# A change to a kernel

A Trainium2 kernel in raw Bass. Each change is traced through the code before it is run; then its result is given, and at the end why.

## The inputs

From the reference program:

~~~python
D_MODEL = 1024
BATCH = 1
SEQ = 1024
DEPTH = 2
GRID_W = 64
CTX_LEN = 256
N_EVEN = (DEPTH + 1) // 2
N_ODD = DEPTH // 2
RET_HEADS = 4
RET_DK = 128
RET_DV = 128
RET_CHUNK = 128
CONV_CH = D_MODEL // 2
CONV_WIDTH = 31
MLA_HEADS = 8
MLA_Q_LORA = D_MODEL // 2
MLA_KV_LORA = D_MODEL // 4
MLA_NOPE = 128
MLA_ROPE = 64
MLA_V = 128
MLA_QK = MLA_NOPE + MLA_ROPE
ATTN_BLOCK = 128
N_EXPERTS = 16
EC_CAPACITY_FACTOR = 2
EXPERT_FF = 1024
ROPE_BASE = 10000.0
EPS = 1e-6
A_QK = RET_HEADS * RET_DK
A_V = RET_HEADS * RET_DV
EVEN_SPLIT = (A_QK, 2 * A_QK, 2 * A_QK + A_V, 2 * A_QK + 2 * A_V, 2 * A_QK + 3 * A_V, 2 * A_QK + 3 * A_V + CONV_CH)
EVEN_IN = 2 * A_QK + 3 * A_V + 2 * CONV_CH
EVEN_MIX = A_V + CONV_CH
ODD_SPLIT = (MLA_Q_LORA, MLA_Q_LORA + MLA_KV_LORA)
ODD_IN = MLA_Q_LORA + MLA_KV_LORA + MLA_ROPE
ODD_MIX = MLA_HEADS * MLA_V
kernel_name = "hybrid_retention_conv_mla_ecmoe_dit"
~~~

The reference program's inputs, by name, type and shape:

~~~text
x: float32 [1, 1024, 1024]
c: float32 [1, 1024]
ctx: float32 [1, 256, 1024]
c_ctx: float32 [1024]
mod_w: float32 [2, 1024, 6144]
mod_b: float32 [2, 6144]
norm1_g: float32 [2, 1024]
norm2_g: float32 [2, 1024]
ev_w_in: float32 [1, 1024, 3584]
ret_decay_f: float32 [1, 4]
ret_decay_b: float32 [1, 4]
ret_gn_g: float32 [1, 512]
conv_w: float32 [1, 31, 512]
conv_b: float32 [1, 512]
conv_ln_g: float32 [1, 512]
conv_ln_b: float32 [1, 512]
ev_w_out: float32 [1, 1024, 1024]
od_w_in: float32 [1, 1024, 832]
mla_q_a_g: float32 [1, 512]
mla_kv_a_g: float32 [1, 256]
mla_w_uq: float32 [1, 512, 1536]
mla_w_ukv: float32 [1, 256, 2048]
mla_qk_g_q: float32 [1, 192]
mla_qk_g_k: float32 [1, 192]
od_w_out: float32 [1, 1024, 1024]
router_w: float32 [2, 1024, 16]
moe_w_gate: float32 [2, 16, 1024, 1024]
moe_w_up: float32 [2, 16, 1024, 1024]
moe_w_down: float32 [2, 16, 1024, 1024]
~~~

## The kernel

This version passes the check below. Parts that the changes do not touch are left out, as marked.

~~~python
from contextlib import ExitStack
import concourse.bass as bass
from concourse import mybir
F32 = mybir.dt.float32
F32R = mybir.dt.float32r
U32 = mybir.dt.uint32
ALU = mybir.AluOpType
ACT = mybir.ActivationFunctionType
AX = mybir.AxisListType
P = 128
D = 1024
KD = D // P
SEQ = 1024
CTX = 256
XT = SEQ // P
CT = CTX // P
NT = XT + CT
TOK = SEQ + CTX
HALF = D // 2
# ... lines 20 to 24 left out
HEADS = 4
# ... lines 26 to 28 left out
UX0 = PADT
UC0 = SEQ + 2 * PADT
UW = TOK + 3 * PADT
# ... lines 32 to 39 stand in the diff
QKD = NOPE + ROPE
QL = 512
KVL = 256
KEYT = NT
NE = 16
FF = 1024
FB = FF // P
CAPX = 2 * SEQ // NE
CAPC = 2 * CTX // NE
PW = KD * 256
PIECE = KD * 512
PIECES = 6
HALVES = 2 * PIECES
RING = 4
ORDER = [(i, b) for i in range(4) for b in range(2)] + [(4, 0), (5, 0), (4, 1), (5, 1)]
TAKEN = [2, 4, 6, 8, 11, 12]
WOUT = KD * D
class Signals:
# ... lines 58 to 63 left out
    def pair(self, name):
        return [self(name + "0"), self(name + "1")]
# ... lines 66 to 68 left out
def tiles_of(nc, st, stage):
    def tile(name, shape, dt=F32):
        return st.enter_context(nc.sbuf_tensor(stage + "_" + name, shape, dt))
# ... lines 72 to 80 left out
def rows(dram, t, n=P):
    return dram[bass.ds(t * P, n), :]
# ... lines 83 to 107 left out
def transpose_tile(nc, g, bank, src, blocks=range(KD)):
    for n, k in enumerate(blocks):
        last = nc.tensor.transpose(g.psum[:, bank + n // 4, (n % 4) * P:(n % 4 + 1) * P],
                                   src[:, k * P:(k + 1) * P], g.ident[:, :])
# ... lines 112 to 117 left out
def per_head(col, width, n=HEADS):
# ... lines 119 to 133 left out
class Front:
    STEPS = EVC * NT
    MODS = 40
    def __init__(self):
        order = [(2 * c + b, "w", 10 * (c - 1) + (8 if c == 1 and b == 0 else 3 if b == 0 else 9))
                 for c in range(1, EVC) for b in range(2)]
        order += [(j, "mod", NT + j) for j in range(self.MODS)]
        order.sort(key=lambda p: (p[2], p[1] == "mod"))
# ... lines 142 to 144 left out
        for n, kind, s in order:
# ... lines 146 to 152 left out
def is_ctx(s):
    return s % NT >= XT
# ... lines 155 to 161 stand in the diff
        sem = Signals(nc, "fr")
        f = Front()
        at = nc.sbuf_base
        arena = tile("arena", [P, 2 * NT * D])
        assert nc.sbuf_base == at + 8 * NT * D
# ... lines 167 to 174 left out
        qk, rp, turned_to = ([work[:, (2 * m + b) * HALF:(2 * m + b + 1) * HALF] for b in range(2)] for m in range(3))
        tmp = work[:, 6 * HALF:7 * HALF]
        cs = [work[:, 7 * HALF + b * 2 * HD:7 * HALF + (b + 1) * 2 * HD] for b in range(2)]
        yf = conv.y[:, :, :].rearrange("p j n -> p (j n)")
        uf = conv.u[:, :, :].rearrange("p j n -> p (j n)")
# ... lines 180 to 185 stand in the diff
        ssq, ms, rstd = ([tile(f"{n}{b}", [P, 1]) for b in range(2)] for n in ("ssq", "ms", "rstd"))
        g0_in = [sem(f"g0_in{k}") for k in range(KD)]
        raw_in, x_in, cs_in = sem.pair("raw_in"), sem.pair("x_in"), sem.pair("cs_in")
        qk_out, rp_out, turned_out = sem.pair("qk_out"), sem.pair("rp_out"), sem.pair("turned_out")
# ... lines 190 to 194 left out
        squared, rstd_set, scaled, h_set = sem("squared"), sem("rstd_set"), sem("scaled"), sem("h_set")
        h_turned, hh_set, hl_set = sem("h_turned"), sem("hh_set"), sem("hl_set")
        hi_set, lo_set, half_free = sem("hi_set"), sem("lo_set"), sem("half_free")
# ... lines 198 to 204 stand in the diff
        def chunk(s):
            return s // NT
# ... lines 207 to 209 left out
            return 2 + s % 3
        def before(steps, s):
# ... lines 212 to 218 stand in the diff
                def load_x(t):
                    if t >= 2:
                        sp.wait_ge(scaled, t)
                    sp.dma_start(x[t % 2], rows(io["tok"], t)).then_inc(x_in[t % 2], 16)
# ... lines 223 to 230 left out
                def load_raw(i):
# ... lines 232 to 240 left out
                    else:
                        src = rows(io["mod_w"], KD + n)
                    sp.dma_start(raw[i % 2][:, :], src).then_inc(raw_in[i % 2], 16)
                def load_cs(s):
# ... lines 245 to 247 left out
                    sp.dma_start(cs[s % 2], rows(io["rope_ret"], s % NT)).then_inc(cs_in[s % 2], 16)
                def store(src, part, s, done):
                    for r in record(s % NT):
# ... lines 251 to 256 stand in the diff
                sp.wait_ge(c_zero, 2)
                load_bias(0)
# ... lines 259 to 270 left out
                for s in range(f.STEPS + 3):
# ... lines 272 to 278 left out
                    if s - 1 in RAW_STORES:
                        c = chunk(s - 1)
                        sp.wait_ge(evac, s - 2 * NT)
                        store(qk[(s - 1) % 2], {3: R_K, 4: R_V, 5: R_GF, 6: R_GB}[c], s - 1, qk_out[(s - 1) % 2])
                    if s - 2 in RP_STORES:
                        sp.wait_ge(rope, ropes(s - 2))
                        store(rp[s % 2], R_K, s - 2, rp_out[s % 2])
# ... lines 286 to 291 stand in the diff
                        n = (s - NT) // 8
                        store_mod(n)
                        if n < 5:
                            load_bias(n + 1)
                for b in range(2):
                    sp.wait_ge(qk_out[b], stored(RAW_STORES, f.STEPS - 2 + b))
# ... lines 298 to 303 stand in the diff
                nc.gpsimd.memset(sc[:, :, :], 0.0).then_inc(c_zero, 1)
                nc.gpsimd.memset(bias[:, :], 0.0).then_inc(c_zero, 1)
                nc.gpsimd.memset(g.mhalf[:, :], -0.5).then_inc(g.mhalf_set, 1)
                for j in range(4):
                    for lo, hi in ((0, UX0), (UX0 + SEQ, UC0), (UC0 + CTX, UW)):
                        nc.gpsimd.memset(conv.u[:, j, lo:hi], 0.0).then_inc(pads, 1)
# ... lines 310 to 319 left out
            def _(pe):
# ... lines 321 to 327 left out
                def turn_h(t):
                    pe.wait_ge(h_set, t + 2)
                    pe.wait_ge(hl_set, t + 1)
                    transpose_tile(nc, g, 0, h[t % 2]).then_inc(h_turned, 1)
                def products(s, b):
                    c, t = divmod(s, NT)
                    m = 2 * c + b
                    order = [(k, n) for k in range(4) for n in range(3)]
                    if s == 0:
                        order = [(k, n) for n in (0, 2, 1) for k in range(4)]
# ... lines 338 to 353 left out
                    for i, (k, n) in enumerate(order):
# ... lines 355 to 361 left out
                    elif t == NT - 1:
                        last.then_inc(half_free, 1)
# ... lines 364 to 369 stand in the diff
                    elif is_ctx(s):
                        pe.wait_ge(evac, s - 2 * NT + 1)
# ... lines 372 to 375 left out
                    transpose_tile(nc, g, 5 + s % 2, src, blocks).then_inc(turned, 1)
# ... lines 377 to 391 left out
                for n in range(2):
                    pe.wait_ge(h_set, n + 1)
# ... lines 394 to 407 left out
            def _(act):
# ... lines 409 to 428 left out
                def evacuate(s):
# ... lines 430 to 439 left out
                    if last in QK:
                        if is_ctx(last):
                            act.wait_ge(turned, last + 1)
# ... lines 443 to 447 left out
                    if c == 3:
                        nc.scalar.activation(dst, src, ACT.Copy, scale=HD ** -0.5).then_inc(evac, 1)
                    elif c < 5:
# ... lines 451 to 456 stand in the diff
                        c, t = divmod(s, NT)
                        c0 = UC0 + P * (t - XT) if t >= XT else UX0 + P * t
                        nc.scalar.copy(conv.u[:, 2 * c:2 * c + 2, c0:c0 + P],
                                       g.psum[:, 5 + s % 2, 0:256].rearrange("p (j n) -> p j n", j=2)).then_inc(turn_copied, 1)
                    else:
                        if s - 2 in QK:
                            act.wait_ge(turned_out[s % 2], stored(QK, s - 2))
                        nc.scalar.copy(turned_to[s % 2], g.psum[:, 5 + s % 2, :]).then_inc(turn_copied, 1)
# ... lines 465 to 470 stand in the diff
                for n in range(2):
                    act.wait_ge(spread, 3 + 2 * n)
# ... lines 473 to 480 left out
                for s in range(f.STEPS + 1):
                    if s + 2 < NT:
# ... lines 483 to 488 stand in the diff
                        high_h(s + 1)
                    for m in f.weights_at.get(s, ()):
                        high_w(m)
            @block.vector
            def _(dve):
                def first_half(n):
# ... lines 495 to 505 left out
                    nc.vector.tensor_tensor(h[0][:, c], h[0][:, c], brow[0][:, c], ALU.add).then_inc(h_set, 1)
                def first_low(n):
                    dve.wait_ge(hh_set, n + 1)
                    nc.vector.tensor_tensor(hl[0][:, 4 * n:4 * n + 4, :], g.psum[:, n, :].rearrange("p (k n) -> p k n", n=P),
                                            hh[0][:, 4 * n:4 * n + 4, :].bitcast(F32), ALU.subtract).then_inc(hl_set, 1)
# ... lines 511 to 513 left out
                def scale(t):
# ... lines 515 to 524 left out
                    nc.vector.tensor_tensor(h[b], h[b], brow[m], ALU.add).then_inc(h_set, 1)
                def low_h(t):
                    dve.wait_ge(hh_set, t + 2)
                    nc.vector.tensor_tensor(hl[t][:, :, :], g.psum[:, 0:2, :].rearrange("p a (k n) -> p (a k) n", n=P),
                                            hh[t][:, :, :].bitcast(F32), ALU.subtract).then_inc(hl_set, 1)
                def low_w(m):
                    b, _ = f.arrived("w", m)
                    dve.wait_ge(hi_set, m + 1)
                    nc.vector.tensor_tensor(wlo[m % 3][:, :, :], slot(b), whi[m % 3][:, :, :].bitcast(F32),
                                            ALU.subtract).then_inc(lo_set, 1)
                def gate_u(s):
                    dve.wait_ge(sig_set, s + 1)
                    if s >= 2:
                        dve.wait_ge(turned, s - 1)
# ... lines 539 to 547 left out
                def rotate(s):
# ... lines 549 to 552 left out
                    if last is not None:
                        dve.wait_ge(turned, last + 1)
# ... lines 555 to 558 left out
                    c = cs[b][:, 0:w].unsqueeze(1).to_broadcast([P, HEADS, w])
# ... lines 560 to 564 left out
                    for n in range(2):
                        nc.vector.tensor_tensor(tv[:, :, :, n, :], sv[:, :, :, 1 - n, :],
                                                sn[:, :, n, :].unsqueeze(1).to_broadcast([P, HEADS, 2, seg]),
                                                ALU.mult).then_inc(rope, 1)
# ... lines 569 to 574 stand in the diff
                    if n == 0:
                        dve.wait_ge(turn_copied, NT * (pair + 1))
                    w = taps[:, j * TAPS + tap:j * TAPS + tap + 1]
                    us = conv.u[:, j, tap:tap + YW]
                    if tap == 0:
                        nc.vector.tensor_scalar(conv.y[:, j, :], us, w, tapb[:, j:j + 1], ALU.mult,
                                                ALU.add).then_inc(conv_set[j], 1)
                    else:
# ... lines 583 to 588 stand in the diff
                first_low(0)
                first_low(1)
                low_w(0)
                scale(1)
                low_w(1)
                low_h(1)
                scale(2)
# ... lines 596 to 599 left out
                for s in range(f.STEPS + 1):
                    if 1 <= s <= 2 * NT:
                        gate_u(s - 1)
                    if 0 < s and s + 2 < NT:
                        scale(s + 2)
# ... lines 605 to 607 left out
                        modulated((s - NT) // 8)
                    for m in f.weights_at.get(s, ()):
# ... lines 610 to 615 stand in the diff
                                convolve(done)
                                done += 1
                assert done == 4 * TAPS
# ... lines 619 to 621 left out
def retention(nc, io, g, conv):
    with ExitStack() as st:
        tile = tiles_of(nc, st, "re")
        sem = Signals(nc, "re")
        dirs = range(2)
        TREC = 4 * HALF
        order = [[XT, XT + 1] + list(range(XT)), [XT + 1, XT] + list(reversed(range(XT)))]
        slots = [8, 9, 3, 4, 0, 7, 1, 6, 2, 5]
        assert 4 * TREC == WOUT
        rec = {t: g.ring[:, n * TREC:(n + 1) * TREC] for n, t in enumerate(slots)}
        carve = Carve(g.ring, NT * TREC)
# ... lines 633 to 645 stand in the diff
        ln = tile("ln", [P, 8])
# ... lines 647 to 659 stand in the diff
            sem("c_" + n) for n in ("cut", "turned", "stat", "root", "shift", "normed", "back", "done"))
        def second(i):
            return i == 1 or i >= 2 + XT // 2
# ... lines 663 to 666 left out
        with nc.Block() as block:
            @block.sync
            def _(sp):
                def load_rec(t):
                    sp.dma_start(rec[t], rows(io["rec_d"], t + CT)[:, 0:TREC]).then_inc(rec_in[t], 16)
                def load_gate(d, i):
                    if i >= 2:
                        sp.wait_ge(gated[d], i - 1)
# ... lines 675 to 691 stand in the diff
                sp.dma_start(g.router[:, :], io["router_w"][0]).then_inc(g.wout_in, 16)
                for i in range(NT):
                    sp.wait_ge(c_done, i + 1)
                    sp.dma_start(rows(io["mix_d"], i)[:, HALF:D], mixc[i % 2][:, :]).then_inc(mixc_out[i % 2], 16)
                    if i == 2:
                        for d in dirs:
                            sp.wait_ge(out_sum[d], 2)
                        load_wout(0)
                    if i == 7:
                        for d in dirs:
                            sp.wait_ge(out_sum[d], 7)
# ... lines 703 to 708 stand in the diff
                            t = order[d][i - 1]
                            sp.wait_ge(added[d], seconds(i - 1))
                            sp.dma_start(rows(io["mix_d"], t)[:, 0:HALF], total[t]).then_inc(total_out, 16)
                for d in dirs:
                    t = order[d][NT - 1]
                    sp.wait_ge(added[d], seconds(NT - 1))
                    sp.dma_start(rows(io["mix_d"], t)[:, 0:HALF], total[t]).then_inc(total_out, 16)
# ... lines 716 to 719 left out
            def _(pe):
                def scores(i, d):
                    r = rec[order[d][i]]
                    pe.wait_ge(rec_in[order[d][i]], 16)
                    if i:
                        pe.wait_ge(masked[d], i)
                    for h in range(HEADS):
                        last = nc.tensor.matmul(g.psum[:, d, h * P:(h + 1) * P], hs(r, h, R_KT * HALF),
                                                hs(r, h, R_QT * HALF), start=True, stop=True)
                    last.then_inc(scored[d], 1)
                def keys_values(i, d):
                    pe.wait_ge(kz_set[d], i + 1)
                    pe.wait_ge(state_set[d], i + 1)
                    for h in range(HEADS):
                        last = nc.tensor.matmul(g.psum[:, 2 + d, h * P:(h + 1) * P], hs(kz[d], h),
                                                hs(rec[order[d][i]], h, R_V * HALF), start=True, stop=True)
                    last.then_inc(kv_sum[d], 1)
# ... lines 737 to 743 stand in the diff
                    for h in range(HEADS):
                        o = g.psum[:, 4 + d, h * P:(h + 1) * P]
                        nc.tensor.matmul(o, hs(sm[d][b], h), hs(rec[order[d][i]], h, R_V * HALF), start=True, stop=False)
                        last = nc.tensor.matmul(o, hs(qx[d][b], h), hs(state[d][b], h), start=False, stop=True)
                    last.then_inc(out_sum[d], 1)
                for d in dirs:
                    scores(0, d)
                for i in range(NT):
                    if i + 1 < NT:
                        for d in dirs:
# ... lines 754 to 758 left out
                    if i + 1 < NT:
                        for d in dirs:
                            keys_values(i, d)
                    for d in dirs:
                        outputs(i, d)
                    pe.wait_ge(c_normed, i + 1)
                    if i:
                        pe.wait_ge(c_done, i)
# ... lines 767 to 782 stand in the diff
                for d in dirs:
                    m = table[:, (1 + 2 * d) * P:(2 + 2 * d) * P].unsqueeze(1).to_broadcast([P, HEADS, P])
                    nc.vector.tensor_tensor(heads_view(intra[d][:, :]), heads_view(intra[d][:, :]), m,
                                            ALU.mult).then_inc(tables_made, 1)
                dve.wait_ge(tables_made, 3)
                def mask(i, d):
                    b = i % 2
                    dve.wait_ge(scored[d], i + 1)
# ... lines 791 to 798 stand in the diff
                        dve.wait_ge(out_sum[d], i)
                    dve.wait_ge(state_set[d], i + 1)
                    for h in range(HEADS):
                        c = slice(h * P, (h + 1) * P)
                        last = nc.vector.scalar_tensor_tensor(state[d][(i + 1) % 2][:, c], state[d][i % 2][:, c],
                                                              decay[:, d * HEADS + h:d * HEADS + h + 1],
                                                              g.psum[:, 2 + d, c], ALU.mult, ALU.add)
                    last.then_inc(state_set[d], 1)
                def moments(i, d):
                    dve.wait_ge(out_sum[d], i + 1)
                    if i:
                        dve.wait_ge(root[d], 2 * i - 1)
                        dve.wait_ge(shift[d], i)
                    for h in range(HEADS):
                        nc.vector.bn_stats(stats[d][:, h, :], g.psum[:, 4 + d, h * P:(h + 1) * P]).then_inc(stat[d], 1)
                    dve.wait_ge(stat[d], 2 * HEADS * i + HEADS)
                    for h in range(HEADS):
                        nc.vector.bn_aggr(mv[d][:, h, :], stats[d][:, h, :]).then_inc(stat[d], 1)
                def shifted(i, d):
                    dve.wait_ge(root[d], 2 * i + 2)
                    if i:
                        dve.wait_ge(normed[d], i)
                    nc.vector.scalar_tensor_tensor(nm[d][:, :], mv[d][:, :, 0], -1.0, rs[d][:, :],
                                                   ALU.mult, ALU.mult).then_inc(shift[d], 1)
# ... lines 823 to 849 left out
                for d in dirs:
                    dve.wait_ge(shift[d], NT)
                    dve.wait_ge(state_set[d], NT)
                dve.wait_ge(c_shift, NT)
            @block.gpsimd
            def _(pool):
                def decayed_keys(i, d):
                    pool.wait_ge(rec_in[order[d][i]], 16)
                    if i:
                        pool.wait_ge(kv_sum[d], i)
                    nc.gpsimd.tensor_tensor(heads_view(kz[d][:, :]),
                                            heads_view(rec[order[d][i]][:, R_K * HALF:(R_K + 1) * HALF]),
                                            per_head(zeta[:, d * HEADS:(d + 1) * HEADS], HD), ALU.mult).then_inc(kz_set[d], 1)
                def gated_output(i, d):
                    b, t = i % 2, order[d][i]
                    pool.wait_ge(normed[d], i + 1)
                    pool.wait_ge(gate_in[d][b], 16 * (i // 2 + 1))
                    if not second(i):
                        nc.gpsimd.tensor_tensor(total[t], xh[d][:, :], gate[d][b], ALU.mult).then_inc(gated[d], 1)
                        return
                    nc.gpsimd.tensor_tensor(xh[d][:, :], xh[d][:, :], gate[d][b], ALU.mult).then_inc(gated[d], 1)
                    pool.wait_ge(gated[d], i + 1)
                    met = order[1 - d].index(t)
                    pool.wait_ge(gated[1 - d], met + 1)
                    nc.gpsimd.tensor_tensor(total[t], total[t], xh[d][:, :], ALU.add).then_inc(added[d], 1)
                def roots(i, d):
                    pool.wait_ge(stat[d], 2 * HEADS * (i + 1))
                    if i:
                        pool.wait_ge(root[d], 2 * i)
                    nc.gpsimd.tensor_scalar(ve[d][:, :], mv[d][:, :, 1], EPS, None, ALU.add).then_inc(root[d], 1)
                    pool.wait_ge(root[d], 2 * i + 1)
# ... lines 881 to 887 stand in the diff
                    if i:
                        gated_output(i - 1, 0)
# ... lines 890 to 897 left out
                    if i + 2 < NT:
                        for d in dirs:
# ... lines 900 to 902 left out
                    for d in dirs:
                        roots(i, d)
                for d in dirs:
# ... lines 906 to 926 stand in the diff
                        act.wait_ge(c_turned, i)
                    c0 = P * i if i < XT else YC0 + P * (i - XT)
                    nc.scalar.copy(ys[:, :].rearrange("p (j n) -> p j n", j=4), conv.y[:, :, c0:c0 + P]).then_inc(c_cut, 1)
                def normalise(i, d):
                    act.wait_ge(shift[d], i + 1)
                    if i:
                        act.wait_ge(gated[d], i)
                        if second(i - 1):
                            act.wait_ge(added[d], seconds(i - 1))
# ... lines 936 to 939 left out
                    last.then_inc(normed[d], 1)
                cut(0)
                for i in range(NT):
# ... lines 943 to 947 left out
                    nc.scalar.activation(yn[:, :], g.psum[:, 6, :], ACT.Identity, bias=cnm[:, 0:1],
                                         scale=crs[:, 0:1]).then_inc(c_normed, 1)
# ... lines 950 to 962 left out
def mixer_out(nc, io, g, layer):
# ... lines 964 to 968 left out
    with ExitStack() as st:
        tile = tiles_of(nc, st, f"mo{layer}")
        sem = Signals(nc, f"mo{layer}")
        carve = Carve(g.ring, WOUT)
# ... lines 973 to 985 left out
        shift = [tile(f"shift{s}", [P, NE]) for s in range(streams)]
        gain_in, a_made = sem("gain_in"), sem("a_made")
        x_in, mix_in, r_in = sem.pair("x_in"), sem.pair("mix_in"), sem.pair("r_in")
        x_out, h_out = sem.pair("x_out"), sem.pair("h_out")
# ... lines 990 to 996 left out
        squared, root = sem("squared"), sem("root")
        scaled, h_set = sem("scaled"), sem("h_set")
# ... lines 999 to 1017 left out
        with nc.Block(no_gpsimd_drain=True) as block:
            @block.sync
            def _(sp):
# ... lines 1021 to 1025 left out
                def load_mix(a):
                    b = a.b
                    if even:
# ... lines 1029 to 1031 left out
                        sp.dma_start(ret[b], rows(io["mix_d"], a.t)[:, 0:HALF]).then_inc(r_in[b], 16)
                    sp.wait_ge(split, a.t + 1)
                    settle(sp, g)
                    if even:
                        sp.dma_start(mix[b][:, HALF:D], rows(io["mix_d"], a.t)[:, HALF:D]).then_inc(mix_in[b], 16)
                    else:
                        sp.dma_start(mix[b], rows(io["mix_d"], a.t)).then_inc(mix_in[b], 16)
                def load_x(a):
# ... lines 1040 to 1044 left out
                    sp.dma_start(x[a.b], rows(src, a.t)).then_inc(x_in[a.b], 16)
                def step(a):
# ... lines 1047 to 1050 left out
                    sp.dma_start(rows(res, a.t), x[a.b]).then_inc(x_out[a.b], 16)
# ... lines 1052 to 1300 left out
            def _(act):
# ... lines 1302 to 1304 left out
                def high_w(n, c):
                    if even and n < 2:
                        for k in range(2 * n, 2 * n + 2):
                            last = nc.scalar.activation(wh[:, k, :], g.ring[:, k * D:(k + 1) * D], ACT.Copy,
                                                        scale=gn[:, k:k + 1])
# ... lines 1310 to 1415 left out
        self.nc, self.io, self.g, self.layer, self.ctx = nc, io, g, layer, layer == 0
# ... lines 1417 to 1419 left out
        self.both = tile("both", [P, 2, 64])
# ... lines 1421 to 1423 left out
        self.found, self.rank_set, self.turned, self.chosen, self.tabled, self.off_in = (
            sem(n) for n in ("found", "rank_set", "turned", "chosen", "tabled", "off_in"))
# ... lines 1426 to 1431 left out
        nc, g, ctx, val, idx, rank, both = self.nc, self.g, self.ctx, self.val, self.idx, self.rank, self.both
# ... lines 1433 to 1447 left out
        for m, table in enumerate((idx, val)):
# ... lines 1449 to 1496 left out
def experts(nc, io, g, layer):
# ... lines 1498 to 1500 left out
    with ExitStack() as st:
        tile = tiles_of(nc, st, f"ex{layer}")
        sem = Signals(nc, f"ex{layer}")
        whi = [tile(f"whi{n}", [P, 4, BANK], F32R) for n in range(RING)]
        wlo = [tile(f"wlo{n}", [P, 4, BANK], F32R) for n in range(RING)]
        carve = Carve(g.ring, PIECES * PIECE)
        xs, ys, h, grow = (carve(D) for n in range(4))
        xh, xl = (tile(n, [P, KD, CAPX], F32R) for n in ("xh", "xl"))
# ... lines 1509 to 1513 left out
        sil_set, h_set = sem("sil_set"), sem("h_set")
# ... lines 1515 to 1528 left out
        with nc.Block(no_gpsimd_drain=True) as block:
# ... lines 1530 to 1741 left out
            def _(dve):
# ... lines 1743 to 1748 left out
                def gated(e, i):
# ... lines 1750 to 1820 left out
class Heads:
    LAG = 2
    OF_HEAD = XT + NT
    ORDER = [0, 1, 8, 2, 9, 3, 4, 5, 6, 7]
# ... lines 1825 to 1829 left out
        self.steps = [(kind, 0, t) for t in self.ORDER for kind in "kq" if kind == "k" or t < XT]
# ... lines 1831 to 1852 left out
    def tile(self, slot):
        n = slot - KEYT
        return n if 0 <= n < self.BATCHES * KEYT else None
# ... lines 1856 to 1864 left out
def latent_attention(nc, io, g):
# ... lines 1866 to 1869 left out
    with ExitStack() as st:
        tile = tiles_of(nc, st, "la")
        sem = Signals(nc, "la")
# ... lines 1873 to 1930 left out
        squared, rstd_set, scaled, h_set = sem("squared"), sem("rstd_set"), sem("scaled"), sem("h_set")
        h_turned, hh_set, hl_set = sem("h_turned"), sem("hh_set"), sem("hl_set")
        q_sum, kv_sum, latq_out, latkv_out = sem("q_sum"), sem("kv_sum"), sem("latq_out"), sem("latkv_out")
# ... lines 1934 to 1940 left out
        scored, max_raw, max_set, exp_set, inv_set, normed = (sem(n) for n in (
            "scored", "max_raw", "max_set", "exp_set", "inv_set", "normed"))
        turned, ph_set, pl_set, summed, o_set = (sem(n) for n in ("turned", "ph_set", "pl_set", "summed", "o_set"))
        o_out = sem.pair("o_out")
        order = hd.ORDER
# ... lines 1946 to 1951 left out
        def turned_to(s):
# ... lines 1953 to 1966 left out
        with nc.Block() as block:
# ... lines 1968 to 2023 left out
            def _(pe):
# ... lines 2025 to 2085 left out
                def turn(tile):
# ... lines 2087 to 2089 left out
                    free = tile if turn_bank(tile) == turn_bank(tile - 1) else tile - 1
# ... lines 2091 to 2153 left out
            def _(act):
# ... lines 2155 to 2222 left out
                def exponents(m):
# ... lines 2224 to 2229 left out
                    nc.scalar.activation(prob[m % 8], scores(m), ACT.Exp, bias=nmax[:, 0:1],
                                         scale=hrq[m // XT % 2][:, m % XT:m % XT + 1],
# ... lines 2232 to 2290 left out
            def _(dve):
# ... lines 2292 to 2295 left out
                def scale(p):
# ... lines 2297 to 2424 left out
            def _(pool):
                def low_w(k):
                    pool.wait_ge(wh_set, k + 1)
                    nc.gpsimd.tensor_tensor(wil[:, k, :], raw_w[:, k, :], wih[:, k, :].bitcast(F32),
                                            ALU.subtract).then_inc(wlp_set, 1)
                def root(p):
# ... lines 2431 to 2526 left out
class Shared:
    def __init__(self, nc, st):
        self.nc = nc
        def tile(name, shape, dt=F32):
            return st.enter_context(nc.sbuf_tensor(name, shape, dt))
# ... lines 2532 to 2534 left out
        self.psum = st.enter_context(nc.psum_tensor("psum", [P, 8, BANK], F32))
# ... lines 2536 to 2550 left out
        self.idx_s = tile("idx_s", [P, NE], U32)
class Conv:
# ... lines 2553 to 2558 stand in the diff
        with ExitStack() as inner:
            conv = Conv(nc, inner)
            front(nc, io, g, conv)
            g.after_front()
            retention(nc, io, g, conv)
# ... lines 2564 to 2573 left out
def lay_out(inputs, np):
# ... lines 2575 to 2597 left out
    table = np.concatenate([np.maximum(i - j, 0), i >= j, np.maximum(j - i, 0), j >= i,
# ... lines 2599 to 2637 left out
    arrays, io = {}, {}
    for name, value in lay_out(inputs, np).items():
        arrays["in_" + name] = np.ascontiguousarray(value)
        io[name] = nc.dram_tensor("in_" + name, value.shape, F32, kind="ExternalInput").ap()
    for name, shape in _SCRATCH.items():
        io[name] = nc.dram_tensor(name, shape, F32, kind="Internal").ap()
# ... lines 2644 to 2647 left out
~~~

## The check

Each version is built for the chip and then run in the instruction-level simulator with its race detector on. The run must end, and the outputs must be finite and agree with the reference within bounds. A version can fail by a data race, a semaphore race, a deadlock, NaN or inf, wrong values, a read of memory that it has not written, or a refusal by the build. The simulator fills memory that was never written with NaN and refuses most reads of bytes that still belong to an earlier tile.

## Change 1, to the kernel above

~~~diff
--- before.py
+++ after.py
@@ -32,8 +32,8 @@
 YC0 = SEQ + PADT
 YW = TOK + PADT
 EVC = 7
-R_QT, R_KT, R_K, R_V, R_GF, R_GB = range(6)
-RECW = 6 * HALF
+R_QT, R_KT, R_K, R_V, R_GF, R_GB, R_QX = range(7)
+RECW = 8 * HALF
 AH = 8
 NOPE = 128
 ROPE = 64
@@ -155,7 +155,7 @@
 def ropes(s):
     return 4 * sum(1 for n in range(2 * NT, min(s, 4 * NT - 1) + 1) if not is_ctx(n))
 def stored(steps, s):
-    return 16 * sum(2 if is_ctx(n) else 1 for n in steps if n <= s and n % 2 == s % 2)
+    return 16 * len([n for n in steps if n <= s and n % 2 == s % 2])
 def front(nc, io, g, conv):
     with ExitStack() as st:
         tile = tiles_of(nc, st, "fr")
@@ -180,6 +180,12 @@
         arow, brow = ([yf[:, (2 * m + n) * D:(2 * m + n + 1) * D] for m in range(2)] for n in range(2))
         gain, gain_row, ones = yf[:, 4 * D:5 * D], arow[1][0:1, :], h[1][0:1, 0:P]
         sig, u = ([yf[:, 4 * D + (2 * m + b) * 256:4 * D + (2 * m + b + 1) * 256] for b in range(2)] for m in range(2))
+        lg, lga, zeta, decay = conv.lg, conv.lga, conv.zeta, conv.decay
+        free = 2 * YW
+        powers = yf[:, free:free + 2 * P + 2]
+        xi = [yf[:, free + 2 * P + 2 + d * HALF:free + 2 * P + 2 + (d + 1) * HALF] for d in range(2)]
+        assert 2 * D <= free and free + 2 * P + 2 + 2 * HALF <= 4 * D
+        qx = [yf[:, 4 * D + d * HALF:4 * D + (d + 1) * HALF] for d in range(2)]
         taps, tapb = tile("taps", [P, 4 * TAPS]), tile("tapb", [P, 4])
         cc, sc = tile("cc", [P, KD * 2]), tile("sc", [P, KD, 32])
         bias, row = tile("bias", [P, BANK]), tile("row", [P, BANK])
@@ -198,7 +204,11 @@
         prod, sig_set, u_set, evac = sem("prod"), sem("sig_set"), sem("u_set"), sem("evac")
         turned, turn_copied = sem("turned"), sem("turn_copied")
         rope, pads = sem("rope"), sem("pads")
+        lg_in, lga_set, logs, log_set = sem("lg_in"), sem("lga_set"), sem("logs"), sem("log_set")
+        powers_in, xi_set = sem("powers_in"), sem("xi_set")
+        qx_set, qx_out = sem("qx_set"), sem("qx_out")
         conv_set = [sem(f"conv_set{j}") for j in range(4)]
+        QUERY = range(2 * NT, 3 * NT)
         QK = range(2 * NT, 4 * NT)
         RAW_STORES = list(range(3 * NT + XT, f.STEPS))
         RP_STORES = [s for s in range(3 * NT, 4 * NT) if not is_ctx(s)]
@@ -212,7 +222,7 @@
             return max([n for n in steps if n < s and n % 2 == s % 2], default=None)
         ROPED = [s for s in QK if not is_ctx(s)]
         def record(t):
-            return [t + CT] + ([t - XT] if t >= XT else [])
+            return [t + CT]
         with nc.Block() as block:
             @block.sync
             def _(sp):
@@ -251,6 +261,7 @@
                         sp.dma_start(rows(io["rec_d"], r)[:, part * HALF:(part + 1) * HALF], src).then_inc(done, 16)
                 sp.dma_start(cc[:, :], io["cc"]).then_inc(c_in, 16)
                 sp.dma_start(gain_row, io["norm1_g"][0:1, :]).then_inc(gain_in, 16)
+                sp.dma_start(lg[:, :], io["ret_logit"].partition_broadcast(P)).then_inc(lg_in, 16)
                 sp.dma_start(g.ident[:, :], io["ident_d"]).then_inc(g.ident_in, 16)
                 for k in range(KD):
                     sp.dma_start(g0[k], rows(io["mod_w"], k)).then_inc(g0_in[k], 16)
@@ -286,6 +297,15 @@
                     if s - 2 in QK:
                         sp.wait_ge(turn_copied, s - 1)
                         store(turned_to[s % 2], R_QT if chunk(s - 2) == 2 else R_KT, s - 2, turned_out[s % 2])
+                    if s - 2 in QUERY:
+                        n = s - 2 - 2 * NT
+                        sp.wait_ge(qx_set, 2 * n + 2)
+                        for d in range(2):
+                            sp.dma_start(rows(io["rec_d"], n + CT)[:, (R_QX + d) * HALF:(R_QX + d + 1) * HALF],
+                                         qx[d]).then_inc(qx_out, 16)
+                    if s == NT + 2:
+                        sp.wait_ge(h_set, NT + 1)
+                        sp.dma_start(powers, io["ret_table"][:, 4 * P:6 * P + 2]).then_inc(powers_in, 16)
                     if s + 1 in ROPED:
                         load_cs(s + 1)
                     if s >= 2 * NT - 2 and s % 8 == 2 and s <= f.MODS + NT:
@@ -298,6 +318,7 @@
                     sp.wait_ge(rp_out[b], stored(RP_STORES, f.STEPS - 2 + b))
                     sp.wait_ge(turned_out[b], stored(QK, f.STEPS - 2 + b))
                 sp.wait_ge(mod_out, 32 * 6)
+                sp.wait_ge(qx_out, 32 * NT)
             @block.gpsimd
             def _(pool):
                 nc.gpsimd.memset(ones, 1.0).then_inc(ones_set, 1)
@@ -364,6 +385,8 @@
                 def turn(s):
                     if s >= 2:
                         pe.wait_ge(turn_copied, s - 1)
+                    if s - 2 in QUERY:
+                        pe.wait_ge(qx_set, 2 * (s - 2 - 2 * NT) + 2)
                     if s < 2 * NT:
                         pe.wait_ge(u_set, s + 1)
                         src, blocks = u[s % 2], range(2)
@@ -451,6 +474,16 @@
                         nc.scalar.copy(dst, src).then_inc(evac, 1)
                     else:
                         nc.scalar.activation(dst, src, ACT.Silu).then_inc(evac, 1)
+                def powers_made():
+                    act.wait_ge(log_set, 1)
+                    act.wait_ge(powers_in, 16)
+                    for d in range(2):
+                        for n in range(HEADS):
+                            col = lg[:, d * HEADS + n:d * HEADS + n + 1]
+                            nc.scalar.activation(xi[d][:, n * P:(n + 1) * P], powers[:, d * P:(d + 1) * P], ACT.Exp, scale=col)
+                            nc.scalar.activation(zeta[:, d * HEADS + n:d * HEADS + n + 1],
+                                                 powers[:, 2 * P + d:2 * P + d + 1], ACT.Exp, scale=col)
+                    nc.scalar.activation(decay[:, :], lg[:, :], ACT.Exp, scale=float(P)).then_inc(xi_set, 1)
                 def copy_turned(s):
                     act.wait_ge(turned, s + 1)
                     if s < 2 * NT:
@@ -465,6 +498,10 @@
                 act.wait_ge(c_in, 16)
                 act.wait_ge(c_zero, 1)
                 nc.scalar.activation(sc[:, :, 0:2], cc[:, :].rearrange("p (k s) -> p k s", s=2), ACT.Silu).then_inc(c_silu, 1)
+                act.wait_ge(logs, 1)
+                nc.scalar.activation(lga[:, :], lga[:, :], ACT.Exp).then_inc(logs, 1)
+                act.wait_ge(logs, 4)
+                nc.scalar.activation(lga[:, :], lga[:, :], ACT.Ln).then_inc(logs, 1)
                 act.wait_ge(spread, 1)
                 nc.scalar.copy(gain, g.psum[:, 0:2, :].rearrange("p a n -> p (a n)")).then_inc(gain_set, 1)
                 square(0)
@@ -483,6 +520,8 @@
                         square(s + 2)
                     if 1 <= s:
                         evacuate(s - 1)
+                    if s == 2 * NT:
+                        powers_made()
                     if 2 <= s <= 4 * NT + 1:
                         copy_turned(s - 2)
                     if s + 1 < NT:
@@ -569,6 +608,14 @@
                     nc.vector.tensor_tensor(out, src, c, ALU.mult).then_inc(rope, 1)
                     dve.wait_ge(rope, base + 3)
                     nc.vector.tensor_tensor(out, out, t3, ALU.add).then_inc(rope, 1)
+                def queries_scaled(s):
+                    n = s - 2 * NT
+                    dve.wait_ge(turned, s + 1)
+                    dve.wait_ge(xi_set, 1)
+                    if n:
+                        dve.wait_ge(qx_out, 32 * n)
+                    for d in range(2):
+                        nc.vector.tensor_tensor(qx[d], g.psum[:, 5 + s % 2, :], xi[d], ALU.mult).then_inc(qx_set, 1)
                 def convolve(n):
                     pair, n = divmod(n, 2 * TAPS)
                     tap, j = n // 2, 2 * pair + n % 2
@@ -583,6 +630,15 @@
                         dve.wait_ge(conv_set[j], tap)
                         nc.vector.scalar_tensor_tensor(conv.y[:, j, :], us, w, conv.y[:, j, :], ALU.mult,
                                                        ALU.add).then_inc(conv_set[j], 1)
+                dve.wait_ge(lg_in, 16)
+                nc.vector.tensor_scalar(lga[:, :], lg[:, :], -1.0, None, ALU.mult).then_inc(lga_set, 1)
+                dve.wait_ge(lga_set, 1)
+                nc.vector.tensor_tensor(lga[:, :], lga[:, :], lg[:, :], ALU.min).then_inc(logs, 1)
+                dve.wait_ge(logs, 2)
+                nc.vector.tensor_scalar(lga[:, :], lga[:, :], 1.0, None, ALU.add).then_inc(logs, 1)
+                nc.vector.tensor_scalar(lg[:, :], lg[:, :], 0.0, None, ALU.min).then_inc(logs, 1)
+                dve.wait_ge(logs, 5)
+                nc.vector.tensor_tensor(lg[:, :], lg[:, :], lga[:, :], ALU.subtract).then_inc(log_set, 1)
                 modulated(0)
                 first_half(0)
                 first_half(1)
@@ -610,6 +666,8 @@
                         low_w(m)
                     if s - 1 in ROPED:
                         rotate(s - 1)
+                    if s - 2 in QUERY:
+                        queries_scaled(s - 2)
                     if s >= NT + 2:
                         for n in range(3 if s < 2 * NT else 2 if s <= 4 * NT else 4):
                             if done < 4 * TAPS:
@@ -633,13 +691,12 @@
         uf = conv.u[:, :, :].rearrange("p j n -> p (j n)")
         total = [uf[:, t * HALF:(t + 1) * HALF] for t in range(NT)]
         gate = [[carve(HALF) for b in range(2)] for d in dirs]
-        intra, xi, xh, kz = ([carve(HALF) for d in dirs] for n in range(4))
+        intra, xh, kz = ([carve(HALF) for d in dirs] for n in range(3))
         sm, qx = ([[carve(HALF) if n == 0 else tile(f"qx{d}{b}", [P, HALF]) for b in range(2)] for d in dirs]
                   for n in range(2))
         state = [[tile(f"state{d}{b}", [P, HALF]) for b in range(2)] for d in dirs]
         table = tile("table", [P, 6 * P + 2])
-        lg, lga, decay = (tile(n, [P, 2 * HEADS]) for n in ("lg", "lga", "decay"))
-        zeta = tile("zeta", [P, 2 * HEADS])
+        lg, zeta, decay = conv.lg, conv.zeta, conv.decay
         stats = [tile(f"stats{d}", [P, HEADS, 6]) for d in dirs]
         mv = [tile(f"mv{d}", [P, HEADS, 2]) for d in dirs]
         ve, rs, nm = ([tile(f"{n}{d}", [P, HEADS]) for d in dirs] for n in ("ve", "rs", "nm"))
@@ -647,13 +704,13 @@
         ys, yn = tile("ys", [P, HALF]), tile("yn", [P, HALF])
         mixc = [tile(f"mixc{b}", [P, HALF]) for b in range(2)]
         cst, cmv, cve, crs, cnm = (tile(n, [P, w]) for n, w in (("cst", 6), ("cmv", 2), ("cve", 1), ("crs", 1), ("cnm", 1)))
-        table_in, lg_in, ln_in, setup, tables_made = (
-            sem(n) for n in ("table_in", "lg_in", "ln_in", "setup", "tables_made"))
+        table_in, ln_in, tables_made = (sem(n) for n in ("table_in", "ln_in", "tables_made"))
+        qx_in = [sem.pair(f"qx_in{d}") for d in dirs]
         rec_in = [sem(f"rec_in{t}") for t in range(NT)]
         gate_in = [sem.pair(f"gate_in{d}") for d in dirs]
-        scored, masked, qx_set, kz_set, kv_sum, out_sum, state_set, stat, root, shift, normed, gated, added = (
+        scored, masked, kz_set, kv_sum, out_sum, state_set, stat, root, shift, normed, gated, added = (
             [sem(f"{n}{d}") for d in dirs] for n in (
-                "scored", "masked", "qx_set", "kz_set", "kv_sum", "out_sum", "state_set", "stat", "root", "shift",
+                "scored", "masked", "kz_set", "kv_sum", "out_sum", "state_set", "stat", "root", "shift",
                 "normed", "gated", "added"))
         total_out, mixc_out = sem("total_out"), sem.pair("mixc_out")
         c_cut, c_turned, c_stat, c_root, c_shift, c_normed, c_back, c_done = (
@@ -675,17 +732,26 @@
                     c = (R_GF + d) * HALF
                     sp.dma_start(gate[d][i % 2], rows(io["rec_d"], order[d][i] + CT)[:, c:c + HALF]).then_inc(
                         gate_in[d][i % 2], 16)
+                def load_qx(d, i):
+                    if i >= 2:
+                        sp.wait_ge(out_sum[d], i - 1)
+                    c = (R_QX + d) * HALF
+                    sp.dma_start(qx[d][i % 2][:, :], rows(io["rec_d"], order[d][i] + CT)[:, c:c + HALF]).then_inc(
+                        qx_in[d][i % 2], 16)
                 def load_wout(n):
                     sp.dma_start(g.ring[:, 2 * n * TREC:2 * (n + 1) * TREC],
                                  io["ev_w_out"][:, 2 * n * TREC:2 * (n + 1) * TREC]).then_inc(g.wout_in, 16)
-                sp.dma_start(lg[:, :], io["ret_logit"].partition_broadcast(P)).then_inc(lg_in, 16)
+                load_rec(XT)
                 sp.dma_start(table[:, :], io["ret_table"]).then_inc(table_in, 16)
-                load_rec(XT)
                 load_rec(XT + 1)
+                for d in dirs:
+                    load_qx(d, 0)
                 sp.dma_start(ln[:, :], io["conv_ln"]).then_inc(ln_in, 16)
                 for i in range(2):
                     for d in dirs:
                         load_gate(d, i)
+                for d in dirs:
+                    load_qx(d, 1)
                 for i in range(2, 2 + XT // 2):
                     for d in dirs:
                         load_rec(order[d][i])
@@ -703,6 +769,7 @@
                         load_wout(1)
                     for d in dirs:
                         if i >= 1 and i + 1 < NT:
+                            load_qx(d, i + 1)
                             load_gate(d, i + 1)
                     if i and second(i - 1):
                         for d in dirs:
@@ -737,7 +804,7 @@
                 def outputs(i, d):
                     b = i % 2
                     pe.wait_ge(masked[d], i + 1)
-                    pe.wait_ge(qx_set[d], i + 1)
+                    pe.wait_ge(qx_in[d][b], 16 * (i // 2 + 1))
                     pe.wait_ge(state_set[d], i + 1)
                     if i:
                         pe.wait_ge(normed[d], i)
@@ -767,16 +834,6 @@
                     transpose_tile(nc, g, 7, yn, range(4)).then_inc(c_back, 1)
             @block.vector
             def _(dve):
-                dve.wait_ge(lg_in, 16)
-                nc.vector.tensor_scalar(lga[:, :], lg[:, :], -1.0, None, ALU.mult).then_inc(setup, 1)
-                dve.wait_ge(setup, 1)
-                nc.vector.tensor_tensor(lga[:, :], lga[:, :], lg[:, :], ALU.min).then_inc(setup, 1)
-                dve.wait_ge(setup, 3)
-                nc.vector.tensor_scalar(lga[:, :], lga[:, :], 1.0, None, ALU.add).then_inc(setup, 1)
-                dve.wait_ge(setup, 5)
-                nc.vector.tensor_scalar(lg[:, :], lg[:, :], 0.0, None, ALU.min).then_inc(setup, 1)
-                dve.wait_ge(setup, 6)
-                nc.vector.tensor_tensor(lg[:, :], lg[:, :], lga[:, :], ALU.subtract).then_inc(setup, 1)
                 for d in dirs:
                     nc.vector.memset(state[d][0][:, :], 0.0).then_inc(state_set[d], 1)
                 dve.wait_ge(tables_made, 1)
@@ -791,8 +848,6 @@
                     if i >= 2:
                         dve.wait_ge(out_sum[d], i - 1)
                     nc.vector.tensor_tensor(sm[d][b][:, :], g.psum[:, d, :], intra[d][:, :], ALU.mult).then_inc(masked[d], 1)
-                    nc.vector.tensor_tensor(qx[d][b][:, :], rec[order[d][i]][:, R_QT * HALF:(R_QT + 1) * HALF], xi[d][:, :],
-                                            ALU.mult).then_inc(qx_set[d], 1)
                 def update(i, d):
                     dve.wait_ge(kv_sum[d], i + 1)
                     if i:
@@ -881,7 +936,6 @@
                     if i:
                         pool.wait_ge(normed[d], i)
                     nc.gpsimd.tensor_tensor(rs[d][:, :], ve[d][:, :], g.mhalf[:, 0:HEADS], ALU.pow).then_inc(root[d], 1)
-                pool.wait_ge(tables_made, 3)
                 for d in dirs:
                     decayed_keys(0, d)
                 for i in range(NT):
@@ -906,21 +960,14 @@
                     gated_output(NT - 1, d)
             @block.scalar
             def _(act):
-                act.wait_ge(setup, 2)
-                nc.scalar.activation(lga[:, :], lga[:, :], ACT.Exp).then_inc(setup, 1)
-                act.wait_ge(setup, 4)
-                nc.scalar.activation(lga[:, :], lga[:, :], ACT.Ln).then_inc(setup, 1)
-                act.wait_ge(setup, 7)
                 act.wait_ge(table_in, 16)
                 for d in dirs:
                     for h in range(HEADS):
                         n = d * HEADS + h
                         col = lg[:, n:n + 1]
                         c = slice(h * P, (h + 1) * P)
-                        nc.scalar.activation(intra[d][:, c], table[:, 2 * d * P:(2 * d + 1) * P], ACT.Exp, scale=col)
-                        nc.scalar.activation(xi[d][:, c], table[:, (4 + d) * P:(5 + d) * P], ACT.Exp, scale=col)
-                        nc.scalar.activation(zeta[:, n:n + 1], table[:, 6 * P + d:6 * P + d + 1], ACT.Exp, scale=col)
-                nc.scalar.activation(decay[:, :], lg[:, :], ACT.Exp, scale=float(P)).then_inc(tables_made, 1)
+                        last = nc.scalar.activation(intra[d][:, c], table[:, 2 * d * P:(2 * d + 1) * P], ACT.Exp, scale=col)
+                last.then_inc(tables_made, 1)
                 act.wait_ge(ln_in, 16)
                 def cut(i):
                     if i:
@@ -2553,6 +2600,8 @@
     def __init__(self, nc, st):
         self.y = st.enter_context(nc.sbuf_tensor("conv_y", [P, 4, YW], F32, side="right"))
         self.u = st.enter_context(nc.sbuf_tensor("conv_u", [P, 4, UW], F32, side="right"))
+        self.lg, self.lga, self.zeta, self.decay = (
+            st.enter_context(nc.sbuf_tensor(n, [P, 2 * HEADS], F32, side="right")) for n in ("lg", "lga", "zeta", "decay"))
 def build(nc, io):
     with ExitStack() as st:
         g = Shared(nc, st)
~~~

### Trace

1. The hunks, in order.
- `R_QX = range(7)`, `RECW = 8 * HALF`: two more 512-column parts per record.
- `stored` and `record`: context records are stored once, at row `t + CT`.
- Front tiles: `lg, lga, zeta, decay` come from `conv`; `powers`, `xi`, `qx` are views of `yf` (that is, `conv.y`).
- Semaphores `lg_in, lga_set, logs, log_set, powers_in, xi_set, qx_set, qx_out`; range `QUERY` = 20..29.
- SP: loads `lg` and `powers`, stores `qx`, and waits for `qx_out` at the end.
- PE: `turn` waits on `qx_set`.
- ACT: `powers_made`, and the Exp and Ln on `lga`.
- DVE: `queries_scaled` and the logarithm chain.
- Retention: `xi`, the set-up chain and the `qx` product go; `load_qx` and `qx_in` come; tables shrink to `intra`; Pool's wait on `tables_made` goes.
- `Conv` gains four 8-column tensors.

2. Records. Seven names unpack `range(7)`, so R_QX = 6, and parts 6 and 7 end at column 8·512 = `RECW`. Does a reader still use the dropped rows `t - XT`? Retention's printed loads all use `rows(io["rec_d"], t + CT)` or `order[d][i] + CT`, so rows 2..11 suffice. `store` loops over `record`, now one DMA of 16, and `stored` counts 16 per step. These agree.

3. Columns of `yf`. `us = conv.u[:, j, tap:tap + YW]` with 31 taps fits `UW = TOK + 3 * PADT` exactly when PADT = 15, matching a centred width-31 convolution. Then YW = 1295, `free` = 2590, `powers` = 2590..2847, `xi` = 2848..3871, `qx` = 4096..5119, and `yf` has 5180 columns. The assert holds: 2048 <= 2590 and 3872 <= 4096. Slice j=2 of `conv.y` is 2590..3884 and j=3 is 3885..5179. The new views thus lie under the second pair of convolution channels, and also over `arow[1]`, `brow[1]`, `sig` and `u`.

4. Earlier owners. Does the `powers` DMA overwrite modulation rows still in use? SP does `sp.wait_ge(h_set, NT + 1)`, which is 11. Tile 0 gives two increments and tiles 1..9 give nine, so all scaling is done. ACT writes `xi` only after `powers_in`, so it inherits that order. `qx` covers `sig` and `u`; `queries_scaled(20)` waits `turned` 21, so PE has finished `turn(18)` and `turn(19)`, the last readers of `u`. `sig` is last read by DVE itself in `gate_u(19)` at s=20, which raises `u_set` to 20; `turn(19)` waits for that, so the wait for `turned` 21 covers this read too. These close.

5. Logarithm chain. DVE's min makes `logs` 1; ACT's Exp makes 2; DVE's add and min make 3 and 4; ACT's Ln makes 5; DVE then subtracts. Each wait (1, 2, 4, 5) has exactly one way to be met. The formula is min(l,0) - ln(1+exp(-|l|)), as before. `lg` is loaded before any SP wait on that result, so no cycle appears. `powers_made` at s=20 waits `log_set` and `powers_in`, the latter issued by SP at s=12. It closes.

6. First trip of the query path, s=22. DVE runs `queries_scaled(20)`:
`dve.wait_ge(turned, s + 1)` = 21, `dve.wait_ge(xi_set, 1)`, then two products from `g.psum[:, 5 + s % 2, :]`, bank 5, all partitions. At the same loop step ACT runs `copy_turned(20)`: `act.wait_ge(turned, s + 1)` = 21, then `nc.scalar.copy(turned_to[s % 2], g.psum[:, 5 + s % 2, :])`, also bank 5, all partitions.
Does anything order these two? DVE waits for `xi_set` from ACT, incremented at s=20, before this copy. It does not wait for `turn_copied` 21. ACT's printed extra wait, `turned_out`, concerns an earlier store and is not reached for s=20, since `s - 2` = 18 is outside `QK`. No `qx_set` wait appears in ACT's `copy_turned`. One increment of `turned` releases both engines.
The Trainium skill's PSUM page states that ScalarE and VectorE reading one bank and quadrant at once raise `PSUM_COLLISION`, reads against reads included, and that the readers mostly get wrong data. This is an unordered bank conflict.

7. Middle and last trips. s=25 uses bank 6 on both engines after `turned` 26. For s=29 both wait `turned` 30 and read bank 6. DVE additionally waits `qx_out` 32·n, e.g. 160 at n=5, which may delay it but does not name ACT's copy of the same tile. The pair repeats at later query tiles.

8. PE reuse of those banks. `turn(22)` waits `turn_copied` 21 and `qx_set` 2, so both readers of bank 5 are finished before the overwrite; `turn(31)` waits `qx_set` 20. PE against the readers closes; only the two readers stay unordered with each other.

9. Reuse of `qx` by the convolution. DVE issues 3 taps a step for s=12..19 (24), then 2 a step from s=20. After s=38 the total is 24 + 38 = 62, so at s=39 it runs numbers 62 and 63: tap 0 of j=2 and j=3. The j=3 write covers all of `qx`. The last query product is at s=31, and SP then issues its DMA with source `qx[d]`. Does DVE wait for `qx_out` 320? `queries_scaled` reaches at most 32·9 = 288; `convolve` waits only `turn_copied` 20. The 320 wait is on SP at the end. So no direct completion wait orders the last two DMA reads with the write at s=39. The DMA page gives a limited same-queue guarantee that an earlier descriptor has finished reading when a later one completes, and a later `cs` load that `rotate` may consume could help; the wait lines there are left out. This is a second, weaker suspicion.
`powers` and `xi` under j=2 are safe: ACT's reads precede `xi_set`, and DVE's reads of `xi` are covered by `turned` 32, which `turn(31)` raises after waiting `qx_set` 20 and which `rotate(33)` waits for.

10. Retention. `load_qx(d, i + 1)` waits `out_sum` i, so the former tenant of that buffer, i-1, has been multiplied. PE waits `qx_in[d][b]` at 16·(i//2+1): 16, 16, 32, ..., 80 at i=9. `zeta`, `decay` and `lg` were written in the front block under the same `conv` tensors. Pool's removed `tables_made` wait guarded only `zeta`; DVE keeps its wait of 3 for `intra`. SP's later loads follow `c_done, i + 1`; the lines that raise `c_done` are left out, so a cycle through `outputs(i + 1)` cannot be settled and is not assumed.

11. Space. The right side grows by four 32-byte-per-partition tensors, and retention gives up two carves and its own copies. Growth is small.

12. Ranking. The conflict of step 6 comes first, at the first query tile: two engines are released by the same value of `turned` onto one bank, with no wait between them on any schedule. The unawaited final `qx` DMA of step 9 is later and of the same class. A stall in retention is only possible and would come later still. The forecast is a data race, reported as a PSUM bank conflict between the ScalarE copy and the VectorE product, or else as the `qx` overwrite.

Verdict before the run: it fails with a data race (chance of passing: 17 in 100).

### Result

The version failed with a data race.

~~~text
PsumBankConflict: PSUM bank conflict (core 0): DVE READ(psum) and the earlier Activation READ(psum) both use PSUM bank 5, partitions 0-31, and nothing orders them: the earlier instruction is Activation instruction #93 and engine DVE is only synchronized with Activation instructions through #92.
Prior Instruction I-3057 : ACT TensorCopy wait:S[fr_turned]>=21 out=[dt.float32@fr_work_set+2048:[[4096, 128], [1, 512]]] in=[dt.float32@psum_set+2560:[[4096, 128], [1, 512]]]  update:S[fr_turn_copied]++1
Current Instruction I-3534 : DVE TensorTensor wait:S[fr_xi_set]>=1 out=[dt.float32@conv_y_set+4096:[[5180, 128], [1, 512]]] in=[dt.float32@psum_set+2560:[[4096, 128], [1, 512]], dt.float32@conv_y_set+2848:[[5180, 128], [1, 512]]] op=AluOpType.mult  update:S[fr_qx_set]++1
~~~

## Trying a fix

Step 6 found it: I-3057 is the copy of tile 20, Activation #93, and I-3534 the product on bank 5; DVE knows Activation only through #92. `queries_scaled` must await `turn_copied` 21. Step 9's overwrite of `qx` lacks its wait too: `qx_out` 320 before `convolve` starts pair 1.

~~~diff
--- before.py
+++ after.py
@@ -612,4 +612,5 @@
                     n = s - 2 * NT
                     dve.wait_ge(turned, s + 1)
+                    dve.wait_ge(turn_copied, s + 1)
                     dve.wait_ge(xi_set, 1)
                     if n:
@@ -622,4 +623,6 @@
                     if n == 0:
                         dve.wait_ge(turn_copied, NT * (pair + 1))
+                        if pair:
+                            dve.wait_ge(qx_out, 32 * NT)
                     w = taps[:, j * TAPS + tap:j * TAPS + tap + 1]
                     us = conv.u[:, j, tap:tap + YW]
~~~

Copy s raises `turn_copied` to s + 1, so each product follows the copy on its bank, and `turn` already waits for both readers. ACT makes that copy in the same loop step, before the high parts of the weights, so no cycle appears. All 320 counts of `qx_out` are issued by step 31, before the wait at step 39. The remaining risk is a second fault in retention, where the lines that raise `c_done` are left out. Chance of passing: 77 in 100.

The patched version passed the check.

The run confirms that the ordered reads pass; the patched version was not run on a chip. The patch cures the fault: each product now reads its bank only after the copy from that bank. `dve.wait_ge(turned, s + 1)` is now redundant, since the copy itself waits for it. The try's "lacks its wait too" is unproven: waits in `rotate` are left out.

## Why change 1 failed

The rule that decides is on the Trainium skill's PSUM page: two engines on one bank and quadrant at once collide, read against read included. Before the change the query product read `rec[order[d][i]]`, in SBUF, and `copy_turned` alone read the turned queries from PSUM. A chip would be harmed if the reads overlap: the page measured error 1004 and mostly wrong data for colliding readers (this kernel was not run on a chip).

The trace in hindsight. The forecast was right, and step 6 decided it. Step 3 rested on PADT = 15, a left-out line; the message's 5180 and 2848 agree with it.

The result does not settle step 9. The patched version waits for all 320 before the second pair of channels, so its pass does not show whether the order was missing. Later `cs` loads may already give it: within one ring a later packet's write comes after an earlier packet's read. That needs every `qx` read to have such a packet behind it on its own ring, and the wait lines of `rotate` are left out.

Step 10's possible stall, resting on left-out `c_done` lines, did not appear in the patched version, whose patch touches no retention line.

To carry over. When a second engine is given an access to a PSUM bank and quadrant that another engine already uses, check that a wait, direct or through other engines, orders the two accesses, even if both are reads. For two readers, a shared wait on the producer, or the producer's wait on both before reuse, does not by itself keep them apart.
